# A change to a kernel

A Trainium2 kernel in Tile for eight cores. Each change is traced through the code before it is run; then its result is given, and at the end why.

## The inputs

From the reference program:

~~~python
D_MODEL = 1024
BATCH = 1
SEQ = 512
DEPTH = 2
DN_HEADS = 8
DN_HEAD_DIM = 128
DN_WIDTH = DN_HEADS * DN_HEAD_DIM
DN_CONV = 4
DN_CHUNK = 64
DA_HEADS = 12
DA_HEAD_DIM = 64
DA_WIDTH = DA_HEADS * DA_HEAD_DIM
DA_PATTERNS = ((128, 1), (512, 4), (2048, 16))
DA_BLOCK = 128
ALIBI_MAX_EXP = 8.0
D_FF = 2816
MACARON_WEIGHT = 0.5
NORM_EPS = 1e-6
N_ADA = 9
IN_SPLITS = (3 * DN_WIDTH, DN_WIDTH, DN_HEADS, DN_HEADS,
             DA_WIDTH, DA_WIDTH, DA_WIDTH, D_MODEL, D_MODEL)
IN_COLS = 3 * DN_WIDTH + DN_WIDTH + 2 * DN_HEADS + 3 * DA_WIDTH + 2 * D_MODEL
kernel_name = "hybrid_deltanet_dilated_attn_macaron_adaln"
_drawn_inputs = setup_float32
def setup_float32(seed: int = 0) -> dict:
    key = jax.random.key(0)
    ks = jax.random.split(key, 24)
    f32 = jnp.float32
    D = D_MODEL
    def nrm(k, shape, scale):
        return jax.random.normal(k, shape, f32) * scale
    x = nrm(ks[0], (BATCH, SEQ, D), 1.0)
    c = nrm(ks[1], (BATCH, D), 1.0)
    ada_w = nrm(ks[2], (DEPTH, D, N_ADA * D), 0.5 * D ** -0.5)
    ada_b = nrm(ks[3], (DEPTH, N_ADA * D), 0.02)
    ln_ffn1 = 1.0 + nrm(ks[4], (DEPTH, D), 0.02)
    ln_mix = 1.0 + nrm(ks[5], (DEPTH, D), 0.02)
    ln_ffn2 = 1.0 + nrm(ks[6], (DEPTH, D), 0.02)
    ffn1_wg = nrm(ks[7], (DEPTH, D, D_FF), D ** -0.5)
    ffn1_wu = nrm(ks[8], (DEPTH, D, D_FF), D ** -0.5)
    ffn1_wd = nrm(ks[9], (DEPTH, D_FF, D), D_FF ** -0.5)
    w_in = nrm(ks[10], (DEPTH, D, IN_COLS), D ** -0.5)
    conv_w = nrm(ks[11], (DEPTH, DN_CONV, 3 * DN_WIDTH), DN_CONV ** -0.5)
    a_log = jnp.log(jax.random.uniform(ks[12], (DEPTH, DN_HEADS), f32, 1.0, 16.0))
    dt = jnp.exp(jax.random.uniform(ks[13], (DEPTH, DN_HEADS), f32,
                                    math.log(1e-3), math.log(1e-1)))
    dt_bias = dt + jnp.log(-jnp.expm1(-dt))
    dn_norm = 1.0 + nrm(ks[14], (DEPTH, DN_HEAD_DIM), 0.02)
    w_a = nrm(ks[15], (DEPTH, DN_WIDTH, D), DN_WIDTH ** -0.5)
    w_b = nrm(ks[16], (DEPTH, DA_WIDTH, D), DA_WIDTH ** -0.5)
    w_o = nrm(ks[17], (DEPTH, D, D), D ** -0.5)
    ffn2_wg = nrm(ks[18], (DEPTH, D, D_FF), D ** -0.5)
    ffn2_wu = nrm(ks[19], (DEPTH, D, D_FF), D ** -0.5)
    ffn2_wd = nrm(ks[20], (DEPTH, D_FF, D), D_FF ** -0.5)
    final_norm = 1.0 + nrm(ks[21], (D,), 0.02)
    return {"x": x, "c": c, "ada_w": ada_w, "ada_b": ada_b,
            "ln_ffn1": ln_ffn1, "ln_mix": ln_mix, "ln_ffn2": ln_ffn2,
            "ffn1_wg": ffn1_wg, "ffn1_wu": ffn1_wu, "ffn1_wd": ffn1_wd,
            "w_in": w_in, "conv_w": conv_w, "a_log": a_log, "dt_bias": dt_bias,
            "dn_norm": dn_norm, "w_a": w_a, "w_b": w_b, "w_o": w_o,
            "ffn2_wg": ffn2_wg, "ffn2_wu": ffn2_wu, "ffn2_wd": ffn2_wd,
            "final_norm": final_norm}
def setup_float32(seed=0):
    import zlib
    import numpy as np
    out = dict(_drawn_inputs(seed))
    spreads = {}
    factors = {'ln_ffn1': 8.0, 'ln_mix': 8.0, 'ln_ffn2': 8.0, 'dn_norm': 8.0, 'final_norm': 2.75}
    for name, (base, spread) in spreads.items():
        noise = np.random.default_rng([zlib.crc32(name.encode()), seed]).standard_normal(out[name].shape)
        drawn = base * np.exp(spread * noise) if base else spread * noise
        out[name] = __import__('jax').numpy.asarray(drawn.astype(out[name].dtype))
    for name, factor in factors.items():
        out[name] = (out[name] * factor).astype(out[name].dtype)
    return out
def setup_inputs():
    return {k: jnp.asarray(v).astype(jnp.bfloat16) for k, v in setup_float32(0).items()}
~~~

## The kernel

This version passes the check below. Parts that the changes do not touch are left out, as marked.

~~~python
import numpy as np
from concourse import mybir, bass
BF = mybir.dt.bfloat16
F32 = mybir.dt.float32
HF = mybir.dt.float16
I32 = mybir.dt.int32
AF = mybir.ActivationFunctionType
ALU = mybir.AluOpType
AX = mybir.AxisListType
GROUPS = [list(range(8))]
CORES = ("core_a", "core_b", "hbm")
DEPTH = 2
T = 256
NH = 2
TO = 32
EPS = 1e-6
RSQRT_MAGIC = 0x5F3759DF
LEVELS = (2, 4, 8, 16, 32, 64)
FT = ((0, 128), (128, 128), (256, 96))
def input_shard_spec():
    return {
        "ada_w": (None, None, CORES),
        "ffn1_wg": (None, None, CORES),
        "ffn1_wu": (None, None, CORES),
        "ffn1_wd": (None, CORES, None),
        "ffn2_wg": (None, None, CORES),
        "ffn2_wu": (None, None, CORES),
        "ffn2_wd": (None, CORES, None),
        "a_log": (None, CORES),
        "dt_bias": (None, CORES),
    }
def _const_f16():
    i = np.arange(128)[:, None]
    j = np.arange(128)[None, :]
    def lower(s):
        return (i // (2 * s) == j // (2 * s)) & ((i // s) % 2 == 1) & ((j // s) % 2 == 0)
    parts = [p.astype(np.float32) for p in ((i == j), (i <= j), (i > j))]
    parts.append(-lower(1).astype(np.float32))
    parts.append(-lower(1).T.astype(np.float32))
    for s in LEVELS:
        parts.append(-lower(s).T.astype(np.float32))
    return np.concatenate(parts, axis=1).astype(np.float16)
def _attn_bias():
    slopes = 2.0 ** (-8.0 * np.arange(1, 13) / 12.0)
    q = np.arange(128)[:, None]
    c = np.arange(512)[None, :]
    d = 384 + q - c
    mult = ((d >= 0) & (d <= 128)).astype(int) + ((d >= 0) & (d % 4 == 0)) + ((d >= 0) & (d % 16 == 0))
    lm = np.where(mult > 0, np.log(np.maximum(mult, 1)), -30000.0)
    out = np.zeros((8, 128, 2, 512), np.float32)
    for core in range(8):
        for s, h in enumerate((core, 8 + core // 2)):
            out[core, :, s, :] = (np.where(mult > 0, -slopes[h] * d, 0.0) + lm) * 8.0
    return out
class K:
    pass
class Plan:
    def __init__(self):
        self.clk = {}
        self.ready = {}
        self.last = {}
        self.psum = set()
        self.now = 0.0
    def t(self, x):
        return self.ready.get(x.tensor.name, 0.0)
    def use(self, eng, cost, outs, ins, lat):
        start = max(self.clk.get(eng, 0.0), self.now)
        for a in ins:
            start = max(start, self.ready.get(a.tensor.name, 0.0))
        for a in outs:
# ... lines 71 to 73 left out
        self.clk[eng] = end
        for a in ins:
            n = a.tensor.name
            self.last[n] = max(self.last.get(n, 0.0), end)
        for a in outs:
            n = a.tensor.name
            self.ready[n] = end + lat
            self.last[n] = max(self.last.get(n, 0.0), end)
        return end
class Eng:
    def __init__(self, raw, name, plan):
        self._raw, self._name, self._plan = raw, name, plan
    def __getattr__(self, op):
        fn = getattr(self._raw, op)
        name, plan = self._name, self._plan
        def call(*args, **kw):
            aps = [a for a in args if hasattr(a, "free_size")]
            outs = []
            if "out" in kw:
                outs.append(kw["out"])
            elif aps:
                outs.append(aps.pop(0))
            if kw.get("accum_out") is not None:
                outs.append(kw["accum_out"])
            ins = aps + [v for k, v in kw.items() if k not in ("out", "accum_out") and hasattr(v, "free_size")]
            n = outs[0].free_size() if outs else 0
            lat = 0.1
            if name == "PE":
                cost = max(0.025, n * 0.0005)
                if ins and ins[-1].dtype == F32:
                    cost *= 4
                lat = 0.2
            elif name == "DVE":
                slow = any(a.dtype not in (HF, BF) or a.tensor.name in plan.psum for a in ins + outs)
                per = 1.05 if slow else (0.26 if op in ("tensor_scalar", "tensor_copy") else 0.52)
                cost = 0.06 + n * per / 1000.0
# ... lines 110 to 113 left out
            if outs:
                plan.use(name, cost, outs, ins, lat)
            return fn(*args, **kw)
        return call
def kernel(tc, ins, outs):
    nc = tc.nc
    pid = nc.sync.partition_id()
    cst_dram = nc.inline_tensor(_const_f16(), name="cst_tab")
    bias_dram = nc.inline_tensor(_attn_bias(), name="attn_bias_tab")
    plan = Plan()
    with (
        tc.sbuf_pool(name="const", bufs=1) as cp,
        tc.sbuf_pool(name="wts", bufs=1) as wp,
        tc.sbuf_pool(name="work", bufs=2) as sp,
        tc.sbuf_pool(name="work1", bufs=1) as s1,
# ... lines 129 to 134 left out
    ):
        V, S, PE, G = Eng(nc.vector, "DVE", plan), Eng(nc.scalar, "ACT", plan), Eng(nc.tensor, "PE", plan), Eng(nc.gpsimd, "Pool", plan)
        SY, SR = nc.sync, nc.scalar
        pools = {"m0": (pm0, 2), "m1": (pm1, 2), "o0": (po0, 1), "o1": (po1, 1), "a0": (pa0, 1), "a1": (pa1, 1)}
        ring = {k: [] for k in pools}
        def bank(key, dt=F32):
            pool, n = pools[key]
            t = pool.tile([128, 512 if dt == F32 else 1024], dt, name=key + {F32: "f", BF: "b", HF: "h"}[dt], tag=key)
            nm = t[:].tensor.name
            plan.psum.add(nm)
            r = ring[key]
            if len(r) >= n:
                plan.ready[nm] = plan.last[nm] = plan.last.get(r[-n], 0.0) + 0.1
            r.append(nm)
            return t
        cst = cp.tile([128, 11 * 128], HF, name="cst")
        NSM = 8 + 48 + 8 + 2 + 24
        sm = cp.tile([NSM, 128], BF, name="smalls")
        ada_rows = [cp.tile([72, 128], BF, name=f"adab{l}") for l in range(DEPTH)]
        ahd = cp.tile([1, 4], BF, name="ahd")
        xin = wp.tile([TO, NH, 1024], BF, name="xin", tag="wd2")
        abias = cp.tile([128, 2, 512], F32, name="abias")
        chain = []
        wclk = [0.0]
        def wload(out, in_, eff=1.0):
            d = SY.dma_start(out=out, in_=in_)
            depth = 6 if len(chain) < 18 else 3
            if len(chain) >= depth:
                tc.add_manual_dep(d.ins, chain[-depth].ins.name, mybir.DependencyInfo(mybir.DependencyClass.Sync, mybir.DependencyReason.DATA), reason="throttle")
            chain.append(d)
            wclk[0] += out.nbytes() / 360e3 / eff
            plan.ready[out.tensor.name] = wclk[0] + 2.0
        SR.dma_start(out=sm[0:8, :], in_=ins["c"][0].rearrange("(a p) -> a p", p=128))
        SR.dma_start(out=cst[:], in_=cst_dram[:])
        ada_t = {}
        def load_ada(l):
            t = wp.tile([128, 8, 1152], BF, name="ada", tag="ada")
            for k in range(8):
                wload(t[:, k, :], ins["ada_w"][l][k * 128 : (k + 1) * 128, :])
            ada_t[l] = t
        load_ada(0)
        for h in range(NH):
            SY.dma_start(out=xin[:, h, :], in_=ins["x"][0][bass.ds(pid * TO + h * T, TO), :])
        row = 8
        lnrow = {}
        for nm in ("ln_ffn1", "ln_mix", "ln_ffn2"):
            for l in range(DEPTH):
                lnrow[nm, l] = row + 8 * l
            SR.dma_start(out=sm[row : row + 16, :], in_=ins[nm][:, :].rearrange("l (a p) -> (l a) p", p=128))
            row += 16
        fin_row, dn_row, cv_row = 56, 64, 66
        SR.dma_start(out=sm[56:64, :], in_=ins["final_norm"][:].rearrange("(a p) -> a p", p=128))
        SR.dma_start(out=sm[64:66, :], in_=ins["dn_norm"][:, :])
        for l in range(DEPTH):
            SR.dma_start(out=ada_rows[l][:], in_=ins["ada_b"][l].rearrange("(g p) -> g p", p=128))
        SR.dma_start(out=ahd[0:1, 0:2], in_=ins["a_log"][:, :].rearrange("l o -> o l"))
        SR.dma_start(out=ahd[0:1, 2:4], in_=ins["dt_bias"][:, :].rearrange("l o -> o l"))
        SY.dma_start(out=sm[66:90, :], in_=ins["conv_w"][:, :, :].rearrange("l j (f c) -> (l j f) c", f=3)[:, bass.ds(pid * 128, 128)])
        W = {}
        def load_ffn(l, n):
            wg = wp.tile([128, 8, 352], BF, name=f"wg{l}{n}", tag=f"wg{n}")
            wu = wp.tile([128, 8, 352], BF, name=f"wu{l}{n}", tag=f"wu{n}")
            wd = wp.tile([128, 3, 1024], BF, name=f"wd{l}{n}", tag=f"wd{n}")
            for q in range(0, 8, 2):
                ks = slice(q, q + 2)
                wload(wg[:, ks, :], ins[f"ffn{n}_wg"][l].rearrange("(k p) c -> p k c", p=128)[:, ks, :])
            for q in range(0, 8, 2):
                ks = slice(q, q + 2)
                wload(wu[:, ks, :], ins[f"ffn{n}_wu"][l].rearrange("(k p) c -> p k c", p=128)[:, ks, :])
            for j, (c0, kt) in enumerate(FT):
                wload(wd[0:kt, j, :], ins[f"ffn{n}_wd"][l][c0 : c0 + kt, :])
            W["ffn", l, n] = (wg, wu, wd)
        def load_mix(l, mid=None):
            win = wp.tile([128, 8, 1024], BF, name=f"win{l}", tag="win")
            wv = wp.tile([128, 8, 130], BF, name=f"wv{l}", tag="wv")
            src = ins["w_in"][l]
            def cols(dst, off, n):
                s = src[:, bass.ds(off, n)].rearrange("(k p) c -> p k c", p=128)
                if n > 64:
                    wload(dst[:, 0:4, :], s[:, 0:4, :], 0.5)
                    wload(dst[:, 4:8, :], s[:, 4:8, :], 0.5)
                else:
                    wload(dst, s, 0.5)
            cols(win[:, :, 0:128], pid * 128, 128)
            cols(win[:, :, 128:256], pid * 128 + 1024, 128)
            cols(win[:, :, 256:384], pid * 128 + 2048, 128)
            cols(wv[:, :, 128:129], pid + 4096, 1)
            cols(wv[:, :, 129:130], pid + 4104, 1)
            if mid is not None:
                mid()
            cols(win[:, :, 384:512], pid * 128 + 3072, 128)
            for f in range(2):
                cols(win[:, :, 512 + f * 128 : 576 + f * 128], pid * 64 + (4112 + f * 768), 64)
                cols(win[:, :, 576 + f * 128 : 640 + f * 128], (pid // 2) * 64 + (4112 + f * 768 + 512), 64)
            cols(wv[:, :, 0:64], pid * 64 + 5648, 64)
            cols(wv[:, :, 64:128], (pid // 2) * 64 + 6160, 64)
            for f in range(2):
                cols(win[:, :, 768 + f * 128 : 896 + f * 128], pid * 128 + (6416 + f * 1024), 128)
            W["mix", l] = [win, wv]
        def load_out(l):
            wa = wp.tile([128, 8, 1024], BF, name=f"wa{l}", tag="wa")
            wb = wp.tile([128, 8, 1024], BF, name=f"wb{l}", tag="wb")
            wo = wp.tile([128, 8, 1024], BF, name=f"wo{l}", tag="ada")
            for q in range(0, 8, 2):
                wload(wb[0:64, q : q + 2, :], ins["w_b"][l][64 * q : 64 * q + 128, :].rearrange("(k p) c -> p k c", p=64))
            for r in range(4):
                wload(wb[64:128, 2 * r, :], ins["w_b"][l][512 + 64 * r : 576 + 64 * r, :])
            for t, nm in ((wa, "w_a"), (wo, "w_o")):
                for q in range(8):
                    wload(t[:, q, :], ins[nm][l][q * 128 : (q + 1) * 128, :])
            W["mix", l] += [wa, wb, wo]
        load_ffn(0, 1)
        load_mix(0, lambda: load_ada(1))
        wload(abias[:], bias_dram[bass.ds(pid, 1), :, :, :].rearrange("a p s c -> (a p) s c"))
        load_out(0)
        load_ffn(0, 2)
        load_ffn(1, 1)
        load_mix(1)
        load_out(1)
        load_ffn(1, 2)
        ident = cst[:, 0:128]
        mU = cst[:, 128:256]
        mL = cst[:, 256:384]
        identb = cp.tile([128, 128], BF, name="identb")
        V.tensor_copy(identb[:], ident)
        ones16 = cp.tile([128, 128], HF, name="ones16")
        V.memset(ones16[:], 1.0)
        ones = cp.tile([128, 128], BF, name="ones")
        V.memset(ones[:], 1.0)
        one1 = cp.tile([128, 2], F32, name="one1")
        V.memset(one1[:, 0:1], 1.0)
        V.memset(one1[:, 1:2], EPS)
        qkb = cp.tile([128, 2], F32, name="qkb")
        V.memset(qkb[:, 0:1], float(np.log(0.5 * 128.0 ** -0.5)))
        V.memset(qkb[:, 1:2], float(np.log(0.5)))
        def lvl_mask(k):
            return cst[:, 384 + 128 * k : 512 + 128 * k]
        ptr = bank("m0", BF)
        PE.transpose(ptr[:, 0:NSM], sm[:], identb[0:NSM, 0:NSM])
        for l in range(DEPTH):
            PE.transpose(ptr[:, 128 + 72 * l : 200 + 72 * l], ada_rows[l][:], identb[0:72, 0:72])
        smt = cp.tile([128, 272], F32, name="smt")
        V.tensor_copy(smt[:, 0:NSM], ptr[:, 0:NSM])
        V.tensor_copy(smt[:, 128:272], ptr[:, 128:272])
        col = lambda j: smt[:, j : j + 1]
        pah = bank("m0")
        PE.matmul(pah[:, 0:4], ones[0:1, :], ahd[:], start=True, stop=True)
        ahc = cp.tile([128, 4], F32, name="ahc")
        V.tensor_copy(ahc[:], pah[:, 0:4])
        S.activation(ahc[:, 0:2], ahc[:, 0:2], AF.Exp)
        V.tensor_scalar(ahc[:, 0:2], ahc[:, 0:2], -1.0, None, op0=ALU.mult)
        ct = cp.tile([128, 8], F32, name="ct")
        cact = cp.tile([128, 8], HF, name="cact")
        S.activation(ct[:], smt[:, 0:8], AF.Tanh, scale=0.5)
        V.scalar_tensor_tensor(ct[:], ct[:], 1.0, smt[:, 0:8], op0=ALU.add, op1=ALU.mult)
        V.tensor_scalar(cact[:], ct[:], 0.5, None, op0=ALU.mult)
        hT = [cp.tile([128, 8, TO], F32, name=f"h{h}") for h in range(NH)]
        for h in range(NH):
            px = bank(f"m{1}", BF)
            for m in range(8):
                PE.transpose(px[:, m * TO : (m + 1) * TO], xin[:, h, m * 128 : (m + 1) * 128], identb[0:TO, 0:TO])
            V.tensor_copy(hT[h][:].rearrange("p a b -> p (a b)"), px[:, 0 : 8 * TO])
        convd = []
        dnh = []
        for l in range(DEPTH):
            dg = cp.tile([128, 12, 128], BF, name=f"convd{l}")
            for j in range(4):
                for f in range(3):
                    V.tensor_scalar(dg[:, f * 4 + j, :], identb[:], col(cv_row + (l * 4 + j) * 3 + f), None, op0=ALU.mult)
            convd.append(dg)
            d = cp.tile([128, 1], F32, name=f"dnh{l}")
            V.tensor_scalar(d[:], col(dn_row + l), 0.5, None, op0=ALU.mult)
            dnh.append(d)
        def exchange(stream, dst, src, **kw):
            t0 = max(plan.t(src), plan.now) + 0.75
            dur = dst.nbytes() / 360e3
            t1 = max(t0, plan.clk.get("X", 0.0)) + dur
            plan.clk["X"] = t1
            plan.ready[dst.tensor.name] = t1 + 0.4
            with tc.collective(replica_groups=GROUPS, shared_outs=[dst], sems=1, stream=stream) as cc:
                inc = cc.remote_dma_broadcast_einops(dst, src, remote_sem=cc.sems[0], **kw)
                cc.wait_inc(cc.sems[0], inc, acquire=[dst])
        mods = {}
        def modulation(l):
            ada = ada_t[l]
            yield [ada]
            pm = bank("o1")
            for m in range(9):
                for k in range(8):
                    PE.matmul(pm[:, m : m + 1], ada[:, k, m * 128 : (m + 1) * 128], cact[:, k : k + 1], start=(k == 0), stop=(k == 7))
            snd = cp.tile([128, 9], F32, name=f"modsnd{l}")
            V.tensor_copy(snd[:], pm[:, 0:9])
            rcv = cp.tile([128, 8, 9], F32, name=f"modrcv{l}")
            exchange("mod", rcv[:], snd[:], repeat="R p f -> S p R f")
            yield [rcv]
            allm = cp.tile([128, 72], F32, name=f"modall{l}")
            V.tensor_tensor(allm[:], rcv[:].rearrange("p a b -> p (a b)"), smt[:, 128 + 72 * l : 200 + 72 * l], op=ALU.add)
            mod = K()
            mod.a, mod.sh, mod.g = [], [], []
            ag = cp.tile([128, 48], F32, name=f"modag{l}")
            shh = cp.tile([128, 24], HF, name=f"modsh{l}")
            for i, (nm, gs) in enumerate((("ln_ffn1", 16.0), ("ln_mix", 0.5), ("ln_ffn2", 16.0))):
                b = 24 * i
                r = lnrow[nm, l]
                V.scalar_tensor_tensor(ag[:, 8 * i : 8 * i + 8], allm[:, b + 8 : b + 16], 1.0, smt[:, r : r + 8], op0=ALU.add, op1=ALU.mult)
                V.tensor_scalar(ag[:, 24 + 8 * i : 32 + 8 * i], allm[:, b + 16 : b + 24], gs, None, op0=ALU.mult)
                V.tensor_copy(shh[:, 8 * i : 8 * i + 8], allm[:, b : b + 8])
                mod.a.append(ag[:, 8 * i : 8 * i + 8])
                mod.g.append(ag[:, 24 + 8 * i : 32 + 8 * i])
                mod.sh.append(shh[:, 8 * i : 8 * i + 8])
            mods[l] = mod
        def bc8(x):
            return x.unsqueeze(2).to_broadcast([128, 8, TO])
        def rsqrt(x, n, tag):
            y = s1.tile([128, n], F32, name="rs_y", tag="rsy" + tag)
            ti = s1.tile([128, n], I32, name="rs_i", tag="rsi" + tag)
            a = s1.tile([128, n], F32, name="rs_a", tag="rsa" + tag)
            V.tensor_scalar(ti[:], x.bitcast(I32), 1, None, op0=ALU.logical_shift_right)
            V.tensor_scalar(y[:].bitcast(I32), ti[:], -1.0, float(RSQRT_MAGIC), op0=ALU.mult, op1=ALU.add)
            for _ in range(2):
                V.tensor_tensor(a[:], y[:], y[:], op=ALU.mult)
                V.scalar_tensor_tensor(a[:], a[:], -0.5, x, op0=ALU.mult, op1=ALU.mult)
                V.scalar_tensor_tensor(y[:], a[:], 1.5, y[:], op0=ALU.add, op1=ALU.mult)
            return y
        ybuf = [cp.tile([128, 8, 8, TO], HF, name=f"ybuf{h}") for h in range(NH)]
        pbuf = ybuf
        oabuf = [cp.tile([128, 8, TO], HF, name=f"oabuf{h}") for h in range(NH)]
        obbuf = [cp.tile([128, 8, TO], HF, name=f"obbuf{h}") for h in range(NH)]
        gbuf = [cp.tile([128, 8, 2, TO], HF, name=f"gbuf{h}") for h in range(NH)]
        def yk(h, k):
            return ybuf[h][:, k, :, :].rearrange("p r t -> p (r t)")
        def normed(h, a, sh, y):
            sq = s1.tile([128, 8, TO], BF, name="sq", tag=f"sq{h}")
            S.activation(sq[:], hT[h][:], AF.Square)
            ha = s1.tile([128, 8, TO], F32, name="ha", tag=f"rtmp{h}")
            V.tensor_tensor(ha[:], hT[h][:], bc8(a), op=ALU.mult)
            yield [sq]
            ps = bank(f"o{h}")
            for m in range(8):
                PE.matmul(ps[:, 0:TO], ones[:], sq[:, m, :], start=(m == 0), stop=(m == 7))
            yield [ps]
            ms = s1.tile([128, TO], F32, name="ms", tag=f"ms{h}")
            V.tensor_scalar(ms[:], ps[:, 0:TO], 1.0 / 1024.0, EPS, op0=ALU.mult, op1=ALU.add)
            r = rsqrt(ms[:], TO, f"n{h}")
            rb = r[:].unsqueeze(1).to_broadcast([128, 8, TO])
            if sh is None:
                V.tensor_tensor(y, ha[:], rb, op=ALU.mult)
            else:
                yt = s1.tile([128, 8, TO], HF, name="yt", tag=f"yt{h}")
                V.tensor_tensor(yt[:], ha[:], rb, op=ALU.mult)
                V.tensor_tensor(y, yt[:], bc8(sh), op=ALU.add)
        def norm(h, mod, kind):
            y = s1.tile([128, 8, TO], HF, name="ysnd", tag=f"ysnd{h}")
            yield from normed(h, mod.a[kind], mod.sh[kind], y[:])
            exchange(f"s{h}", ybuf[h][:], y[:], repeat="R p m t -> S p m R t")
            yield [ybuf[h]]
        def residual(h, psrc, g):
            tmp = s1.tile([128, 8, TO], F32, name="rtmp", tag=f"rtmp{h}")
            V.tensor_tensor(tmp[:], psrc.rearrange("p (m t) -> p m t", m=8), bc8(g), op=ALU.mult)
            V.tensor_tensor(hT[h][:], hT[h][:], tmp[:], op=ALU.add)
        def ffn(h, l, n, mod, kind):
            wg, wu, wd = W["ffn", l, n]
            yield from norm(h, mod, kind)
            act = s1.tile([128, 3, T], HF, name="act", tag=f"qkv{h}")
            yield [wg]
            for j, (c0, mt) in enumerate(FT):
# ... lines 401 to 403 left out
                t = s1.tile([128, T], F32, name="sil_t", tag=(f"tv{h}", f"zg{h}")[j % 2])
                S.activation(t[:mt], pg[:mt, 0:T], AF.Tanh, scale=0.5)
                yield [wu]
                for k in range(8):
                    PE.matmul(pg[:mt, T : 2 * T], wu[:, k, c0 : c0 + mt], yk(h, k), start=(k == 0), stop=(k == 7))
                V.scalar_tensor_tensor(t[:mt], t[:mt], 1.0, pg[:mt, 0:T], op0=ALU.add, op1=ALU.mult)
                V.scalar_tensor_tensor(act[:mt, j, :], t[:mt], 1.0 / 64.0, pg[:mt, T : 2 * T], op0=ALU.mult, op1=ALU.mult)
                yield None
            part = s1.tile([128, 8, 8, TO], HF, name="part", tag=f"P4{h}")
# ... lines 413 to 429 left out
            for r in range(8):
                PE.matmul(pr[:, 0:T], ident, pbuf[h][:, r, :, :].rearrange("p m t -> p (m t)"), start=(r == 0), stop=(r == 7))
            yield [pr]
            residual(h, pr[:, 0:T], mod.g[kind])
        mixc = {}
        for l in range(DEPTH):
            c = K()
            c.dg, c.dnh = convd[l], dnh[l]
            c.S = cp.tile([128, 128], F32, name=f"state{l}")
            c.Sb = None
            c.kT, c.vt, c.xin = [None, None], [None, None], [None, None]
            c.scan_done = [False, False]
            c.ybg, c.gates = [None, None], [None, None]
            mixc[l] = c
        def proj(pdst, win, h, m):
            for k in range(8):
                PE.matmul(pdst, win[:, k, m * 128 : (m + 1) * 128], yk(h, k), start=(k == 0), stop=(k == 7))
        def out_mm(pdst, w, rcv, half_odd=False):
            for m in range(8):
                for r in range(8):
                    kk = 64 if (half_odd and r % 2 == 1) else 128
                    PE.matmul(pdst[:, m * TO : (m + 1) * TO], w[:kk, r, m * 128 : (m + 1) * 128], rcv[:kk, r, :], start=(r == 0), stop=(r == 7))
                if m % 2 == 1:
                    yield None
        def attention(h, l):
            win, wv, wa, wb, wo = W["mix", l]
            c = mixc[l]
            A = f"a{h}"
            yield [win]
            pda = bank(A)
            proj(pda[:, 0:T], win, h, 4)
            yield None
            proj(pda[:, T : 2 * T], win, h, 5)
            qkT = cp.tile([128, 2, T], HF, name="qkT", tag=f"qkT{h}")
            S.copy(qkT[:].rearrange("p a b -> p (a b)"), pda[:])
# ... lines 465 to 469 left out
            vt = cp.tile([128, 2, 128], HF, name="vt", tag=f"vt{h}")
# ... lines 471 to 478 left out
            gsnd = s1.tile([128, 8, 2, TO], HF, name="gsnd", tag=f"pT{h}")
# ... lines 480 to 485 left out
            ob = s1.tile([128, T], HF, name="ob", tag=f"ob{h}")
            for s in range(2):
                rows = slice(64 * s, 64 * s + 64)
                pT = s1.tile([128, 4, T], HF, name="pT", tag=f"pT{h}")
                for t in range(2):
# ... lines 491 to 497 left out
                    sc = s1.tile([128, 512], F32, name="sc", tag=f"sc{h}")
                    mx = s1.tile([128, 2], F32, name="mx", tag=f"mx{h}")
# ... lines 500 to 502 left out
                    p = s1.tile([128, 512], HF, name="p", tag=f"p{h}")
                    ls = s1.tile([128, 1], F32, name="ls", tag=f"ls{h}")
# ... lines 505 to 527 left out
            ybg = s1.tile([128, 8, TO], F32, name="ybg", tag=f"ybg{h}")
# ... lines 529 to 531 left out
        def mixer(h, l, mod):
            win, wv, wa, wb, wo = W["mix", l]
            c = mixc[l]
            MB, OB = f"m{h}", f"o{h}"
# ... lines 536 to 538 left out
            xq = cp.tile([128, 3, 3 + T], HF, name="xq", tag=f"xq{h}")
# ... lines 540 to 556 left out
            ba = s1.tile([128, 2, 2], F32, name="ba", tag=f"ba{h}")
# ... lines 558 to 562 left out
            qkv = s1.tile([128, 3, T], HF, name="qkv", tag=f"qkv{h}")
            tt_ = s1.tile([128, 2, T], F32, name="ctanh", tag=f"c2{h}")
# ... lines 565 to 574 left out
            tv = s1.tile([128, T], F32, name="tv", tag=f"tv{h}")
            S.activation(tv[:], pc2[:, 0:T], AF.Tanh, scale=0.5)
            beta = s1.tile([128, 2], F32, name="beta", tag=f"beta{h}")
            S.activation(beta[:], ba[:, :, 0], AF.Tanh, scale=0.5)
            sq = s1.tile([128, 2, T], BF, name="sqqk", tag=f"E{h}")
# ... lines 580 to 582 left out
            hb = s1.tile([128, 2], F32, name="hb", tag=f"hb{h}")
            V.tensor_scalar(hb[:], beta[:], 0.5, None, op0=ALU.mult)
            ga = s1.tile([128, 2], F32, name="ga", tag=f"ga{h}")
            V.tensor_scalar(ga[:], ba[:, :, 1], ahc[:, 2 + l : 3 + l], None, op0=ALU.add)
            na = s1.tile([128, 2], F32, name="na", tag=f"na{h}")
# ... lines 588 to 594 left out
            lnq = s1.tile([128, 2, T], F32, name="lnq", tag=f"c2{h}")
            S.activation(lnq[:].rearrange("p a b -> p (a b)"), pss[:], AF.Ln, scale=0.25, bias=one1[:, 1:2])
            rqk = s1.tile([128, 2, T], HF, name="rqk", tag=f"rqk{h}")
# ... lines 598 to 601 left out
            gh = s1.tile([128, 2, 2], HF, name="gh", tag=f"gh{h}")
            gl = s1.tile([128, 2], F32, name="gl", tag=f"gl{h}")
# ... lines 604 to 607 left out
            gU = s1.tile([128, 2, 2, 128], HF, name="gU", tag=f"gU{h}")
# ... lines 609 to 624 left out
            E = s1.tile([128, 2, 2, 128], HF, name="E", tag=f"E{h}")
            S.activation(E[:].rearrange("p a b c -> p (a b c)"), pD[:], AF.Exp)
            eg = s1.tile([128, 262], F32, name="eg", tag=f"eg{h}")
            S.activation(eg[:], pe2[:, 0:262], AF.Exp)
            qkn = s1.tile([128, 2, T], HF, name="qkn", tag=f"qkn{h}")
# ... lines 630 to 635 left out
            Em = s1.tile([128, 2, 2, 128], HF, name="Em", tag=f"Em{h}")
# ... lines 637 to 646 left out
            M = s1.tile([128, 2, 128], HF, name="M", tag=f"M{h}")
# ... lines 648 to 653 left out
            TT = sp.tile([128, 2, 2, 128], HF, name="TT", tag=f"TT{h}")
            V.tensor_tensor(TT[:, :, 0, :], M[:], b2(lvl_mask(0)), op=ALU.mult)
            N = s1.tile([128, 2, 128], HF, name="N", tag=f"N{h}")
            S.copy(N[:].rearrange("p t c -> p (t c)"), pN[:, 0:256])
            bg = s1.tile([128, 2], F32, name="bg", tag=f"bg{h}")
            V.tensor_tensor(bg[:], beta[:], eg[:, 256:258], op=ALU.mult)
            AT = s1.tile([128, 2, 128], HF, name="AT", tag=f"AT{h}")
# ... lines 661 to 664 left out
            Ns = s1.tile([128, 6, 2, 128], HF, name="Ns", tag=f"P4{h}")
# ... lines 666 to 668 left out
            kbg = s1.tile([128, 2, 128], HF, name="kbg", tag=f"kbg{h}")
            kd = s1.tile([128, 2, 128], HF, name="kd", tag=f"kd{h}")
            vb = s1.tile([128, 2, 128], HF, name="vb", tag=f"vb{h}")
# ... lines 672 to 676 left out
            for i in range(6):
                pX = bank(MB)
                X = sp.tile([128, 2, 128], HF, name="X", tag=f"X{h}")
# ... lines 680 to 683 left out
                if i == 0:
                    qg = s1.tile([128, T], HF, name="qg", tag=f"qg{h}")
# ... lines 686 to 692 left out
                Tn = sp.tile([128, 2, 2, 128], HF, name="TT", tag=f"TT{h}")
                V.tensor_tensor(Tn[:].rearrange("p a b c -> p (a b c)"), pY[:], TT[:].rearrange("p a b c -> p (a b c)"), op=ALU.add)
                TT = Tn
                if i == 2:
                    pz = bank(OB)
                    proj(pz[:, 0:T], win, h, 3)
                    tz = s1.tile([128, T], F32, name="tz", tag=f"tv{h}")
                    S.activation(tz[:], pz[:, 0:T], AF.Tanh, scale=0.5)
                    zg = s1.tile([128, T], F32, name="zg", tag=f"zg{h}")
# ... lines 702 to 707 left out
            wT = s1.tile([128, 2, 128], HF, name="wT", tag=f"N{h}")
# ... lines 709 to 713 left out
            for t in range(2):
                yield [wT] + ([c.Sb] if c.Sb is not None else [])
                first = c.Sb is None
                pU = bank(MB)
                PE.matmul(pU[:, 0:128], TT[:, t, 1, :], vb[:, t, :], start=True, stop=first)
                if not first:
                    PE.matmul(pU[:, 0:128], wT[:, t, :], c.Sb[:], start=False, stop=True)
                yield [pU]
                vn = s1.tile([128, 128], HF, name="vn", tag=f"vn{h}")
                V.tensor_copy(vn[:], pU[:, 0:128])
                yield [vn]
                last = h == NH - 1 and t == 1
                if not last:
                    pS = bank(MB)
                    PE.matmul(pS[:, 0:128], kd[:, t, :], vn[:], start=True, stop=True)
                osl = po[:, t * 128 : (t + 1) * 128]
                if not first:
                    PE.matmul(osl, c.Sb[:], qg[:, t * 128 : (t + 1) * 128], start=True, stop=False)
                PE.matmul(osl, vn[:], AT[:, t, :], start=first, stop=True)
                if not last:
                    yield [pS]
                    Sb = sp.tile([128, 128], HF, name="Sb", tag="Sb")
# ... lines 736 to 738 left out
                    else:
                        V.scalar_tensor_tensor(Sb[:], c.S[:], eg[:, 260 + t : 261 + t], pS[:, 0:128], op0=ALU.mult, op1=ALU.add)
                        if not (h == NH - 1):
                            V.scalar_tensor_tensor(c.S[:], c.S[:], eg[:, 260 + t : 261 + t], pS[:, 0:128], op0=ALU.mult, op1=ALU.add)
                    c.Sb = Sb
            c.scan_done[h] = True
            yield [po]
            so = s1.tile([128, T], BF, name="so", tag=f"rqk{h}")
            S.activation(so[:], po[:, 0:T], AF.Square)
            ogz = s1.tile([128, T], F32, name="ogz", tag=f"gU{h}")
            V.scalar_tensor_tensor(ogz[:], po[:, 0:T], c.dnh[:], zg[:], op0=ALU.mult, op1=ALU.mult)
            yield [so]
            pos = bank(MB)
            for t in range(2):
                PE.matmul(pos[:, t : t + 1], so[:, t * 128 : (t + 1) * 128], ones[:, 0:1], start=True, stop=True)
            yield [pos]
            s2 = s1.tile([128, 2], F32, name="s2", tag=f"s2{h}")
            V.tensor_scalar(s2[:], pos[:, 0:2], 1.0 / 128.0, EPS, op0=ALU.mult, op1=ALU.add)
            r2 = rsqrt(s2[:], 2, f"o{h}")
            dgo = s1.tile([128, 2, 128], HF, name="diag", tag=f"M{h}")
            for i in range(2):
                V.tensor_scalar(dgo[:, i, :], ident, r2[:, i : i + 1], None, op0=ALU.mult)
            yield [dgo]
            pob = bank(MB)
            PE.matmul(pob[:, 0:T], ones16[:], dgo[:].rearrange("p a b -> p (a b)"), start=True, stop=True)
            yield [pob]
            oa = s1.tile([128, 8, TO], HF, name="oa", tag=f"oa{h}")
            V.tensor_tensor(oa[:].rearrange("p a b -> p (a b)"), ogz[:], pob[:, 0:T], op=ALU.mult)
            exchange(f"s{h}", oabuf[h][:], oa[:], rearrange="R p S t -> S p R t")
            yield [oabuf[h], wa]
            pya = bank(MB)
            yield from out_mm(pya, wa, oabuf[h])
            yield [pya]
            mgt = s1.tile([128, 8, TO], F32, name="mgt", tag=f"rtmp{h}")
            V.scalar_tensor_tensor(mgt[:], gbuf[h][:, :, 0, :], 1.0, pya[:, 0:T].rearrange("p (m t) -> p m t", m=8), op0=ALU.add, op1=ALU.mult)
            while c.ybg[h] is None:
                yield 0.5
            yield [c.ybg[h]]
            mg = s1.tile([128, 8, TO], HF, name="mgb", tag=f"mgb{h}")
            V.tensor_tensor(mg[:], mgt[:], c.ybg[h][:], op=ALU.add)
            yield [mg, wo]
            pho = bank(MB)
# ... lines 781 to 783 left out
        def final(h):
            y = s1.tile([128, 8, TO], HF, name="yfin", tag=f"ysnd{h}")
            yield from normed(h, smt[:, fin_row : fin_row + 8], None, y[:])
            yield [y]
            pf = bank(f"m{h}", HF)
            for m in range(8):
                PE.transpose(pf[0:TO, m * 128 : (m + 1) * 128], y[:, m, :], ident)
            yield [pf]
            fo = s1.tile([TO, 1024], BF, name="fo", tag=f"P4{h}")
            V.tensor_copy(fo[:, 0:512], pf[0:TO, 0:512])
            S.copy(fo[:, 512:1024], pf[0:TO, 512:1024])
            yield [fo]
            fr = wp.tile([TO, 8, 1024], BF, name=f"fr{h}", tag=("wa", "win")[h])
            exchange(f"s{h}", fr[:], fo[:], repeat="R p c -> S p R c")
            SY.dma_start(out=outs[0][0, h * T : (h + 1) * T, :].rearrange("(r p) c -> p r c", p=TO), in_=fr[:])
        def half(h):
            for l in range(DEPTH):
                while l not in mods:
                    yield 0.5
                yield from ffn(h, l, 1, mods[l], 0)
                if h == 0 and l == 0:
                    spawn(modulation(1), 5)
                yield from mixer(h, l, mods[l])
                yield from ffn(h, l, 2, mods[l], 2)
            yield from final(h)
        gens = []
        def spawn(g, prio):
            gens.append([plan.now, prio, g])
        for _ in modulation(0):
            pass
        spawn(half(0), 0)
        spawn(half(1), 1)
        while gens:
            pe = plan.clk.get("PE", 0.0)
            e = min(gens, key=lambda e: (max(e[0], pe), e[1]))
            plan.now = e[0]
            try:
                r = next(e[2])
            except StopIteration:
                gens.remove(e)
                continue
            if r is None:
                pass
            elif isinstance(r, float):
                e[0] = max(e[0], pe) + r
            else:
                e[0] = max([e[0]] + [plan.t(x[:]) for x in r])
~~~

## The check

Each version is built for the chip and then run in the instruction-level simulator with its race detector on. The run must end, and the outputs must be finite and agree with the reference within bounds. A version can fail by a data race, a semaphore race, a deadlock, NaN or inf, wrong values, a read of memory that it has not written, or a refusal by the build. The simulator fills memory that was never written with NaN and refuses most reads of bytes that still belong to an earlier tile. Tile gives a tile its slot at its first write; tiles of one tag take their slots in the order in which the code first writes them, while other ready work may be reordered; a deadlock over slots is found when the kernel is built.

## Change 1, to the kernel above

~~~diff
--- before.py
+++ after.py
@@ -118,6 +118,7 @@
 def kernel(tc, ins, outs):
     nc = tc.nc
     pid = nc.sync.partition_id()
+    pid_act = nc.scalar.partition_id()
     cst_dram = nc.inline_tensor(_const_f16(), name="cst_tab")
     bias_dram = nc.inline_tensor(_attn_bias(), name="attn_bias_tab")
     plan = Plan()
@@ -147,9 +148,11 @@
                 plan.ready[nm] = plan.last[nm] = plan.last.get(r[-n], 0.0) + 0.1
             r.append(nm)
             return t
-        cst = cp.tile([128, 11 * 128], HF, name="cst")
-        NSM = 8 + 48 + 8 + 2 + 24
-        sm = cp.tile([NSM, 128], BF, name="smalls")
+        idt = cp.tile([128, 128], HF, name="idt")
+        cst = cp.tile([128, 10 * 128], HF, name="cst")
+        csm = cp.tile([8, 128], BF, name="csm")
+        sm = cp.tile([48, 128], BF, name="smalls")
+        sm2 = cp.tile([34, 128], BF, name="smalls2")
         ada_rows = [cp.tile([72, 128], BF, name=f"adab{l}") for l in range(DEPTH)]
         ahd = cp.tile([1, 4], BF, name="ahd")
         xin = wp.tile([TO, NH, 1024], BF, name="xin", tag="wd2")
@@ -164,8 +167,8 @@
             chain.append(d)
             wclk[0] += out.nbytes() / 360e3 / eff
             plan.ready[out.tensor.name] = wclk[0] + 2.0
-        SR.dma_start(out=sm[0:8, :], in_=ins["c"][0].rearrange("(a p) -> a p", p=128))
-        SR.dma_start(out=cst[:], in_=cst_dram[:])
+        SR.dma_start(out=csm[:], in_=ins["c"][0].rearrange("(a p) -> a p", p=128))
+        SR.dma_start(out=idt[:], in_=cst_dram[:, 0:128])
         ada_t = {}
         def load_ada(l):
             t = wp.tile([128, 8, 1152], BF, name="ada", tag="ada")
@@ -174,22 +177,23 @@
             ada_t[l] = t
         load_ada(0)
         for h in range(NH):
-            SY.dma_start(out=xin[:, h, :], in_=ins["x"][0][bass.ds(pid * TO + h * T, TO), :])
-        row = 8
+            SR.dma_start(out=xin[:, h, :], in_=ins["x"][0][bass.ds(pid_act * TO + h * T, TO), :])
+        SR.dma_start(out=ada_rows[0][:], in_=ins["ada_b"][0].rearrange("(g p) -> g p", p=128))
+        row = 0
         lnrow = {}
         for nm in ("ln_ffn1", "ln_mix", "ln_ffn2"):
             for l in range(DEPTH):
                 lnrow[nm, l] = row + 8 * l
             SR.dma_start(out=sm[row : row + 16, :], in_=ins[nm][:, :].rearrange("l (a p) -> (l a) p", p=128))
             row += 16
-        fin_row, dn_row, cv_row = 56, 64, 66
-        SR.dma_start(out=sm[56:64, :], in_=ins["final_norm"][:].rearrange("(a p) -> a p", p=128))
-        SR.dma_start(out=sm[64:66, :], in_=ins["dn_norm"][:, :])
-        for l in range(DEPTH):
-            SR.dma_start(out=ada_rows[l][:], in_=ins["ada_b"][l].rearrange("(g p) -> g p", p=128))
+        fin_row, dn_row, cv_row = 48, 56, 58
+        SR.dma_start(out=sm2[0:8, :], in_=ins["final_norm"][:].rearrange("(a p) -> a p", p=128))
+        SR.dma_start(out=sm2[8:10, :], in_=ins["dn_norm"][:, :])
+        SR.dma_start(out=sm2[10:34, :], in_=ins["conv_w"][:, :, :].rearrange("l j (f c) -> (l j f) c", f=3)[:, bass.ds(pid_act * 128, 128)])
+        SR.dma_start(out=ada_rows[1][:], in_=ins["ada_b"][1].rearrange("(g p) -> g p", p=128))
         SR.dma_start(out=ahd[0:1, 0:2], in_=ins["a_log"][:, :].rearrange("l o -> o l"))
         SR.dma_start(out=ahd[0:1, 2:4], in_=ins["dt_bias"][:, :].rearrange("l o -> o l"))
-        SY.dma_start(out=sm[66:90, :], in_=ins["conv_w"][:, :, :].rearrange("l j (f c) -> (l j f) c", f=3)[:, bass.ds(pid * 128, 128)])
+        SR.dma_start(out=cst[:], in_=cst_dram[:, 128:1408])
         W = {}
         def load_ffn(l, n):
             wg = wp.tile([128, 8, 352], BF, name=f"wg{l}{n}", tag=f"wg{n}")
@@ -252,9 +256,9 @@
         load_mix(1)
         load_out(1)
         load_ffn(1, 2)
-        ident = cst[:, 0:128]
-        mU = cst[:, 128:256]
-        mL = cst[:, 256:384]
+        ident = idt[:]
+        mU = cst[:, 0:128]
+        mL = cst[:, 128:256]
         identb = cp.tile([128, 128], BF, name="identb")
         V.tensor_copy(identb[:], ident)
         ones16 = cp.tile([128, 128], HF, name="ones16")
@@ -268,43 +272,49 @@
         V.memset(qkb[:, 0:1], float(np.log(0.5 * 128.0 ** -0.5)))
         V.memset(qkb[:, 1:2], float(np.log(0.5)))
         def lvl_mask(k):
-            return cst[:, 384 + 128 * k : 512 + 128 * k]
-        ptr = bank("m0", BF)
-        PE.transpose(ptr[:, 0:NSM], sm[:], identb[0:NSM, 0:NSM])
-        for l in range(DEPTH):
-            PE.transpose(ptr[:, 128 + 72 * l : 200 + 72 * l], ada_rows[l][:], identb[0:72, 0:72])
+            return cst[:, 256 + 128 * k : 384 + 128 * k]
+        hT = [cp.tile([128, 8, TO], F32, name=f"h{h}") for h in range(NH)]
         smt = cp.tile([128, 272], F32, name="smt")
-        V.tensor_copy(smt[:, 0:NSM], ptr[:, 0:NSM])
-        V.tensor_copy(smt[:, 128:272], ptr[:, 128:272])
+        ahc = cp.tile([128, 4], F32, name="ahc")
+        ct = cp.tile([128, 16], F32, name="ct")
+        cact = cp.tile([128, 8], HF, name="cact")
         col = lambda j: smt[:, j : j + 1]
-        pah = bank("m0")
-        PE.matmul(pah[:, 0:4], ones[0:1, :], ahd[:], start=True, stop=True)
-        ahc = cp.tile([128, 4], F32, name="ahc")
-        V.tensor_copy(ahc[:], pah[:, 0:4])
-        S.activation(ahc[:, 0:2], ahc[:, 0:2], AF.Exp)
-        V.tensor_scalar(ahc[:, 0:2], ahc[:, 0:2], -1.0, None, op0=ALU.mult)
-        ct = cp.tile([128, 8], F32, name="ct")
-        cact = cp.tile([128, 8], HF, name="cact")
-        S.activation(ct[:], smt[:, 0:8], AF.Tanh, scale=0.5)
-        V.scalar_tensor_tensor(ct[:], ct[:], 1.0, smt[:, 0:8], op0=ALU.add, op1=ALU.mult)
-        V.tensor_scalar(cact[:], ct[:], 0.5, None, op0=ALU.mult)
-        hT = [cp.tile([128, 8, TO], F32, name=f"h{h}") for h in range(NH)]
-        for h in range(NH):
-            px = bank(f"m{1}", BF)
-            for m in range(8):
-                PE.transpose(px[:, m * TO : (m + 1) * TO], xin[:, h, m * 128 : (m + 1) * 128], identb[0:TO, 0:TO])
-            V.tensor_copy(hT[h][:].rearrange("p a b -> p (a b)"), px[:, 0 : 8 * TO])
-        convd = []
-        dnh = []
-        for l in range(DEPTH):
-            dg = cp.tile([128, 12, 128], BF, name=f"convd{l}")
-            for j in range(4):
-                for f in range(3):
-                    V.tensor_scalar(dg[:, f * 4 + j, :], identb[:], col(cv_row + (l * 4 + j) * 3 + f), None, op0=ALU.mult)
-            convd.append(dg)
-            d = cp.tile([128, 1], F32, name=f"dnh{l}")
-            V.tensor_scalar(d[:], col(dn_row + l), 0.5, None, op0=ALU.mult)
-            dnh.append(d)
+        convd = [cp.tile([128, 12, 128], BF, name=f"convd{l}") for l in range(DEPTH)]
+        dnh = [cp.tile([128, 1], F32, name=f"dnh{l}") for l in range(DEPTH)]
+        def startup():
+            pc = bank("m0", BF)
+            PE.transpose(pc[:, 0:8], csm[:], identb[0:8, 0:8])
+            S.activation(ct[:, 0:8], pc[:, 0:8], AF.Tanh, scale=0.5)
+            V.scalar_tensor_tensor(ct[:, 8:16], ct[:, 0:8], 1.0, pc[:, 0:8], op0=ALU.add, op1=ALU.mult)
+            V.tensor_scalar(cact[:], ct[:, 8:16], 0.5, None, op0=ALU.mult)
+            for h in range(NH):
+                px = bank("m1", BF)
+                for m in range(8):
+                    PE.transpose(px[:, m * TO : (m + 1) * TO], xin[:, h, m * 128 : (m + 1) * 128], identb[0:TO, 0:TO])
+                V.tensor_copy(hT[h][:].rearrange("p a b -> p (a b)"), px[:, 0 : 8 * TO])
+            ptr = bank("m0", BF)
+            PE.transpose(ptr[:, 128:200], ada_rows[0][:], identb[0:72, 0:72])
+            PE.transpose(ptr[:, 0:48], sm[:], identb[0:48, 0:48])
+            V.tensor_copy(smt[:, 128:200], ptr[:, 128:200])
+            V.tensor_copy(smt[:, 0:48], ptr[:, 0:48])
+        def late_consts():
+            yield 3.0
+            ptr = bank("a0", BF)
+            PE.transpose(ptr[:, 0:34], sm2[:], identb[0:34, 0:34])
+            PE.transpose(ptr[:, 72:144], ada_rows[1][:], identb[0:72, 0:72])
+            V.tensor_copy(smt[:, 48:82], ptr[:, 0:34])
+            V.tensor_copy(smt[:, 200:272], ptr[:, 72:144])
+            pah = bank("a0")
+            PE.matmul(pah[:, 0:4], ones[0:1, :], ahd[:], start=True, stop=True)
+            V.tensor_copy(ahc[:], pah[:, 0:4])
+            S.activation(ahc[:, 0:2], ahc[:, 0:2], AF.Exp)
+            V.tensor_scalar(ahc[:, 0:2], ahc[:, 0:2], -1.0, None, op0=ALU.mult)
+            for l in range(DEPTH):
+                for j in range(4):
+                    for f in range(3):
+                        V.tensor_scalar(convd[l][:, f * 4 + j, :], identb[:], col(cv_row + (l * 4 + j) * 3 + f), None, op0=ALU.mult)
+                    yield 0.5
+                V.tensor_scalar(dnh[l][:], col(dn_row + l), 0.5, None, op0=ALU.mult)
         def exchange(stream, dst, src, **kw):
             t0 = max(plan.t(src), plan.now) + 0.75
             dur = dst.nbytes() / 360e3
@@ -380,7 +390,7 @@
             if sh is None:
                 V.tensor_tensor(y, ha[:], rb, op=ALU.mult)
             else:
-                yt = s1.tile([128, 8, TO], HF, name="yt", tag=f"yt{h}")
+                yt = s1.tile([128, 8, TO], HF, name="yt", tag=f"sq{h}")
                 V.tensor_tensor(yt[:], ha[:], rb, op=ALU.mult)
                 V.tensor_tensor(y, yt[:], bc8(sh), op=ALU.add)
         def norm(h, mod, kind):
@@ -793,7 +803,7 @@
             V.tensor_copy(fo[:, 0:512], pf[0:TO, 0:512])
             S.copy(fo[:, 512:1024], pf[0:TO, 512:1024])
             yield [fo]
-            fr = wp.tile([TO, 8, 1024], BF, name=f"fr{h}", tag=("wa", "win")[h])
+            fr = wp.tile([TO, 8, 1024], BF, name=f"fr{h}", tag=("win", "wa")[h])
             exchange(f"s{h}", fr[:], fo[:], repeat="R p c -> S p R c")
             SY.dma_start(out=outs[0][0, h * T : (h + 1) * T, :].rearrange("(r p) c -> p r c", p=TO), in_=fr[:])
         def half(h):
@@ -809,10 +819,13 @@
         gens = []
         def spawn(g, prio):
             gens.append([plan.now, prio, g])
-        for _ in modulation(0):
-            pass
+        order = tc.manual_schedule(engines={mybir.EngineType.PE, mybir.EngineType.Activation, mybir.EngineType.DVE, mybir.EngineType.Pool})
+        order.__enter__()
+        startup()
+        spawn(modulation(0), 0)
         spawn(half(0), 0)
         spawn(half(1), 1)
+        spawn(late_consts(), 4)
         while gens:
             pe = plan.clk.get("PE", 0.0)
             e = min(gens, key=lambda e: (max(e[0], pe), e[1]))
@@ -828,3 +841,4 @@
                 e[0] = max(e[0], pe) + r
             else:
                 e[0] = max([e[0]] + [plan.t(x[:]) for x in r])
+        order.__exit__(None, None, None)
~~~

### Trace

1. The diff in order.
 - `pid_act` is a second core id, on the ACT queue.
 - `cst` is split into `idt` (128 columns) and `cst` (1280); `sm` into `csm` (8 rows), `sm` (48) and `sm2` (34).
 - The loads of `xin` and `conv_w` move from SY to SR; the `cst` load goes last.
 - `lnrow`, `fin_row`, `dn_row`, `cv_row`, `mU`, `mL` and `lvl_mask` get new offsets.
 - Setup becomes `startup()` (banks m0, m1) and a generator `late_consts()` (bank a0).
 - `yt` takes tag `sq{h}`; the `fr` tags swap between `win` and `wa`.
 - `modulation(0)` is spawned instead of drained.
 - `tc.manual_schedule` fixes the order of PE, ACT, DVE and Pool from `startup()` on.

2. Row indices. `sm` rows: ln_ffn1 0–15, ln_mix 16–31, ln_ffn2 32–47; `smt[:, 0:48]` takes them unchanged. `sm2`: final norm 0–7, dn_norm 8–9, conv 10–33, copied to `smt[:, 48:82]`, so final is 48, dn 56, conv 58–81. The last conv read is 58 + (1*4+3)*3 + 2 = 81. The ada rows land at 128:200 and 200:272, which is what `128 + 72 * l` reads. All agree.

3. Mask columns. The table has 11 blocks; the load takes columns 128:1408, ten blocks, into a tile of 1280. `mU` was block 1 and is now 0; `mL` was 2, now 1; `lvl_mask(0)` was at 384, now 256. `lvl_mask(7)` ends at 1280, which is the tile's end. The mixer lines that use the masks are partly left out; the printed use goes through `lvl_mask`.

4. Operands. `PE.transpose(pc[:, 0:8], csm[:], identb[0:8, 0:8])` has matching shapes, as have the 48-, 72- and 34-row ones. The Trainium skill, on PSUM, warns that a 2-byte transpose writes pairs as words; every count here (8, 32, 72, 48, 34) and every start (0, 72, 128, multiples of 32) is even, so each element lands in place. `scalar_tensor_tensor(ct[:, 8:16], ct[:, 0:8], 1.0, pc[:, 0:8])` has one PSUM tensor input, within the limit of one for VectorE. ACT and DVE both read `pc`; the DVE op also reads `ct[:, 0:8]`, which ACT writes, so the two reads of that bank are ordered by data. `pid_act` is used only in SR transfers, the engine it was made on.

5. Space. `idt` plus `cst` is 2816 bytes, as before. The two extra small tiles add 512 bytes, `ct` 32; dropping `yt0` and `yt1` frees 1024. The total shrinks.

6. Does a fixed order let a reader be emitted before `late_consts` writes? Its outputs are `smt[:, 48:82]`, `smt[:, 200:272]`, `ahc`, `convd`, `dnh`. In the plan, `modulation(0)` waits for `ada`: 8*128*1152*2 bytes / 360e3 = 6.55, plus 2, about 8.5 µs. PE is near 3.7 µs after `startup`, so `late_consts` resumes near 6.7 and then yields 0.5 eight times. If modulation takes PE to about 24.6 first, the polling halves move 0.5 past PE and `late_consts` has the smallest key. The halves begin after the modulation exchange, and then wait on the ybuf exchange (0.75 + 1.46 + 0.4) before any ffn matmul. The mixer comes a whole ffn later. `modulation(1)` is spawned only after `ffn(0, 0, 1)`. So the writes of `convd`, `ahc` and columns 200:272 precede their readers, and `final` is last. `modulation(0)` reads only columns 0:48 and 128:200, written in `startup`. Closed.

7. `yt` in `sq{h}`, bufs=1. `sq` is read by eight PE matmuls into `ps`; `ms` reads `ps`, `r` follows, then `yt` is written on DVE. The slot is free before that write by data flow. The next `sq` waits for the DVE add that reads `yt`, emitted earlier. One half runs its norms one after another. Both tiles are 512 bytes. Closed.

8. Can fixed orders and PSUM slots form a cycle? The shape to look for: a generator holds a one-buffer bank over a yield, another generator allocates the same bank, and its DVE evacuation is emitted ahead of the first tile's evacuation. `o1` is shared by `modulation` and half 1. `modulation` emits its matmuls and `V.tensor_copy(snd[:], pm[:, 0:9])` with no yield between, so it never holds `pm` open. Could it start while `normed(1)` is between `ps` and `ms`? `modulation(0)` finishes before `mods[0]` exists, so half 1 has no norm open. `modulation(1)` is spawned when half 0 ends its first ffn; `ada` 1 is planned for about 26, so it runs at the first idle PE slot. Half 1 is then behind, in its first ffn's matmuls or partial-sum exchange, past its first norm and before the mixer norm. The ffn's banks are partly left out, so this closes on timing, with some doubt.

9. `a0` in `late_consts`: `ptr` is evacuated by two copies before `pah` is allocated, with no yield between, and attention uses `a0` only tens of microseconds later. In `startup`, each m0 or m1 tile is evacuated in the same straight code. No cycle.

10. Weight slots. `xin` occupies `wd2`; its readers, the `startup` transposes, do not depend on later weights. The second `ada` load waits for `modulation(0)`; `wo0` on the same tag waits for `modulation(1)`, emitted before any `wo` use. `win1` needs half 1's layer-0 projections; half 0 reaches layer-1 `win` only after two more ffns, by which time those projections are emitted.

11. The `fr` swap. `fr0` on `win` waits for the last layer-1 `win` read, half 1's projection at `if i == 2`. Half 0 must still pass its scan, oa exchange, merge and a whole ffn before `final(0)`, during whose waits half 1 is emitted. On `wa` it would have waited for half 1's `out_mm`, later and behind another exchange; the swap lessens the hazard. `fr1` on `wa` follows both `out_mm` uses. Each slot is 16 KiB, as is `fr`.

12. Exchanges. Each stream keeps its order and every core emits the same program, so a fixed Pool order is the same on all cores. No new semaphore is used.

13. Weighing. The offsets and first writes agree. The riskiest new access is the mixer's read of `convd` and `ahc` written by `late_consts`; the first ffn's waits and the eight `yield 0.5` trips put the writes ahead. The remaining doubt is a slot cycle under the fixed order, chiefly at `o1` and in the lines left out. The forecast is a pass, with deadlock the likeliest alternative.

Verdict before the run: it passes the check (chance of passing: 71 in 100).

### Result

The version passed the check.

## Why change 1 passed

A near version deadlocked:

~~~text
concourse.bass_interp.DeadlockException: Deadlock detected!
Tile fr0_4218 (needed by I-4219, InstRemoteDMABroadcastHostgenTriggerAnt from kernel.py::324) is waiting for a slot of tag 'wa' of pool 'wts' (bufs=1); all of that tag's slots are held by wa1_285.
If the tiles on a line above must be live at the same time, raise bufs= for their tag or give some of them another tag.
Core 0, ins I-4220, InstRegisterAlu from kernel.py::324 deadlocked waiting for instruction I-4219, InstRemoteDMABroadcastHostgenTriggerAnt from kernel.py::324 to start in instruction I-4220
[cut]
~~~

From that version to this one:

~~~diff
--- before.py
+++ after.py
@@ -804,5 +804,5 @@
             S.copy(fo[:, 512:1024], pf[0:TO, 512:1024])
             yield [fo]
-            fr = wp.tile([TO, 8, 1024], BF, name=f"fr{h}", tag=("wa", "win")[h])
+            fr = wp.tile([TO, 8, 1024], BF, name=f"fr{h}", tag=("win", "wa")[h])
             exchange(f"s{h}", fr[:], fo[:], repeat="R p c -> S p R c")
             SY.dma_start(out=outs[0][0, h * T : (h + 1) * T, :].rearrange("(r p) c -> p r c", p=TO), in_=fr[:])
~~~

The riskiest place was the slot taken by `fr` in `final`. In the code `wts` has `bufs=1`, so a tile gets its slot, at its first write, only once every access to the tag's earlier tile is done.

With `tag=("wa", "win")[h]`, `fr0` needs the slot of `wa1`. The last printed reads of `wa1` are `out_mm(pya, wa, oabuf[h])` for half 1, which need half 1's `oa` exchange. The near version's message shows the wait: `fr0_4218`, needed by the broadcast I-4219, waits for `wa`, held by `wa1_285`, and I-4220 waits for I-4219 to start. It does not print the rest of the cycle. The `cc.wait_inc` in `exchange` only declares a count and holds no engine, so what stands still is the broadcast itself, which cannot start without its slot. Likely, half 0's final broadcast stands ahead of half 1's `oa` exchange in the order that `tc.manual_schedule` fixes, so `wa1` is never freed.

With `tag=("win", "wa")[h]`, `fr0` takes `win`. The last printed read of it is half 1's `proj(pz[:, 0:T], win, h, 3)`, ahead of the scan and of the `oa` exchange. `fr1` takes `wa` after half 1's own `out_mm`.

The kernel before the change has `("wa", "win")` too and passed. It has no `manual_schedule`, so ready work of half 1 could likely move ahead of the blocked broadcast.

On a chip. No chip run of this version is shown, and a pass in the simulator leaves that open.

The trace in hindsight. The forecast was right. Step 11 decided it: on `wa`, `fr0` "would have waited for half 1's `out_mm`, later and behind another exchange", which is the wait the near version died of. Step 13 put the risk at the mixer's reads and the doubt chiefly at `o1`, not at the slot of `fr0`, where the near version failed.

Step 11's "last layer-1 `win` read" rests on left-out lines: `attention` also binds `win`, and some of its lines are not printed. Its claim that half 1 is emitted during half 0's waits is a timing estimate, as are the times in step 6 and the positions in step 8. Steps 3, 6, 8 and 9 lean on left-out lines of `mixer`, `ffn` and `attention`. The pass settles for the simulator the `o1` doubt and the mixer's reads of `convd` and `ahc`. No second fault was named.

To carry over. When a change fixes instruction order across interleaved halves, check for each tile that reuses a one-buffer tag which half reads the old tile last, and whether that read needs an exchange emitted behind the new tile's first write.
